# A change to a kernel

A Trainium2 kernel in Tile. Each change is traced through the code before it is run; then its result is given, and at the end why.

## The inputs

From the reference program:

~~~python
D_MODEL = 1024
BATCH = 1
SEQ = 256
DEPTH = 1
MEM_LEN = 256
DA_HEADS = 4
DA_HEAD_DIM = 64
DA_V_DIM = 2 * DA_HEAD_DIM
DA_QK_WIDTH = DA_HEADS * 2 * DA_HEAD_DIM
DA_WIDTH = DA_HEADS * DA_V_DIM
RW_HEADS = 4
RW_HEAD_DIM = 64
RW_WIDTH = RW_HEADS * RW_HEAD_DIM
RW_DECAY_LORA = 64
RW_AAA_LORA = 64
RW_GATE_LORA = 128
RW_COLS = 3 * RW_WIDTH + RW_DECAY_LORA + RW_AAA_LORA + RW_GATE_LORA
MEM_HEADS = 4
MEM_HEAD_DIM = 64
MEM_WIDTH = MEM_HEADS * MEM_HEAD_DIM
D_MIX = DA_WIDTH + RW_WIDTH + MEM_WIDTH
D_IN = 2 * DA_QK_WIDTH + DA_WIDTH + RW_COLS + MEM_WIDTH
Q_BLOCK = 128
N_GROUPS = 4
EXPERTS_PER_GROUP = 4
N_EXPERTS = N_GROUPS * EXPERTS_PER_GROUP
TOP_K_IN_GROUP = 2
D_EXPERT = 512
RMS_EPS = 1e-6
RW_GN_EPS = 64e-5
MASK_VALUE = -1e30
DEPTH_2 = 2
HEAD_DIM = 64
N_HEADS = D_MODEL // HEAD_DIM
A_HEADS = N_HEADS // 2
A_BRANCHES = ((128, 1), (512, 4), (2048, 16))
B_HEADS = N_HEADS - A_HEADS
B_Q_RANK = D_MODEL // 4
IDX_HEADS = 8
IDX_DIM = 32
TOPK_MAX = 256
def setup_inputs(seed=0):
    out = dict(first_inputs(seed))
    for name, value in second_inputs(seed + 1).items():
        if name != "x":
            out[name + "_2"] = value
    return out
def setup_inputs(seed=0):
    import zlib
    import numpy as np
    out = dict(_drawn_inputs(seed))
    spreads = {}
    factors = {'da_lambda_q2': 2.722,
     'da_lambda_k2': 22.514,
     'rw_w2': 22.561,
     'rw_k_k': 23.313,
     'rw_k_a': 3.92,
     'rw_gn_w': 18.435,
     'rw_gn_b': 29.231,
     'mem_norm': 7.357,
     'mem_q_norm': 7.652,
     'mem_k_norm': 8.0,
     'b_group_router': 15.965,
     'b_expert_router': 30.75,
     'final_g_2': 23.823,
     'hyb_cq_g_2': 49.007,
     'swa_sinks_2': 11.321,
     'da_q_norm': 8.0,
     'da_k_norm': 5.717,
     'da_lambda_q1': 46.376,
     'da_lambda_k1': 64.0,
     'da_subln': 6.274,
     'ffn_norm': 6.031,
     'norm_g_2': 2.695,
     'rel_bias_table_2': 3.867}
    for name, (base, spread) in spreads.items():
        noise = np.random.default_rng([zlib.crc32(name.encode()), seed]).standard_normal(out[name].shape)
        drawn = base * np.exp(spread * noise) if base else spread * noise
        out[name] = jnp.asarray(drawn.astype(out[name].dtype))
    for name, factor in factors.items():
        out[name] = (out[name] * factor).astype(out[name].dtype)
    return out
~~~

## The kernel

This version passes the check below. Parts that the changes do not touch are left out, as marked.

~~~python
import itertools
import math
from contextlib import ExitStack, contextmanager
import numpy as np
import concourse.bacc as _bacc
import concourse.bass as bass
import concourse.tile as _tile
from concourse import mybir
from concourse.bass_utils import run_bass_kernel_spmd as _run
F32 = mybir.dt.float32
F32R = mybir.dt.float32r
BF16 = mybir.dt.bfloat16
I32 = mybir.dt.int32
# ... lines 14 to 19 left out
T = 256
# ... lines 21 to 23 left out
class Net:
    def __init__(self, ctx, tc, I):
        self.ctx, self.tc, self.nc, self.I = ctx, tc, tc.nc, I
        nc = self.nc
        self.const = ctx.enter_context(tc.tile_pool(name="const", bufs=1))
        self.wk = ctx.enter_context(tc.tile_pool(name="wk", bufs=2))
        self.dram = ctx.enter_context(tc.tile_pool(name="dram", bufs=1, space=DRAM))
        self.raw0 = ctx.enter_context(tc.tile_pool(name="raw0", bufs=RAW))
# ... lines 32 to 38 left out
    def banks(self, **count):
        self.nbank = count
        with self.tc.tile_pool(name=self.nm("pp"), bufs=1, space=PSUM) as self.pp:
# ... lines 42 to 50 left out
    def setup(self):
        nc = self.nc
        self.ident = self.const.tile([128, 128], F32, name="ident")
# ... lines 54 to 56 left out
        self.mhalf = self.const.tile([128, 1], F32, name="mhalf")
        nc.gpsimd.memset(self.mhalf, -0.5)
        self.cols = self.const.tile([128, NCOL], F32, name="cols")
        nc.scalar.dma_start(self.cols, self.I["cols"])
# ... lines 61 to 66 left out
        r = next(self.ring).tile([128, 4096], F32, name=self.nm("raw"), tag="raw")
# ... lines 68 to 72 left out
        hi = self.wsp.tile([128, 1024], F32R, name=self.nm("wh"), tag="wh")
# ... lines 74 to 87 left out
    def prep(self, h, gain):
        nc = self.nc
        xh = self.wk.tile([128, 8, T], F32R, name=self.nm("xh"), tag="xh", bufs=1)
        xl = self.wk.tile([128, 8, T], F32R, name=self.nm("xl"), tag="xl", bufs=1)
        rs = []
        for t in range(2):
            for a in range(2):
# ... lines 95 to 102 left out
                dh = xh[:, a * 4:a * 4 + 4, t * 128:(t + 1) * 128]
                nc.scalar.copy(dh, xf)
                nc.vector.tensor_sub(xl[:, a * 4:a * 4 + 4, t * 128:(t + 1) * 128], xf, dh.bitcast(F32))
# ... lines 106 to 109 left out
        return xh, xl, rs
    def proj2(self, w, ncol, xh, xl, first):
# ... lines 112 to 115 left out
        def one(t, k):
# ... lines 117 to 119 left out
            self.mm3(out[t][:, :ncol], (xh[:, k, ts], xl[:, k, ts]), (hi[:, s], lo[:, s]), k == 0, k == 7)
# ... lines 121 to 134 left out
                pools += [st.enter_context(self.tc.tile_pool(name=self.nm("raw"), bufs=extra))] * extra
# ... lines 136 to 140 left out
    def phase(self):
        with self.tc.tile_pool(name=self.nm("ph"), bufs=2) as p:
            self.ph = p
# ... lines 144 to 146 left out
    def ffn(self, h, idx):
        nc = self.nc
        xh, xl, rs = self.prep(h, f"ffn_g{idx}")
        hh = self.ph.tile([128, 22, T], F32R, name=self.nm("hh"), tag="hh", bufs=1)
        hl = self.ph.tile([128, 22, T], F32R, name=self.nm("hl"), tag="hl", bufs=1)
        wsrc = self.I[f"ffn{idx}"]
        for j in range(6):
            n = 512 if j < 5 else 256
            if j < 5:
                wg = self.load(wsrc[2 * j])
                g = self.proj2(wg, 512, xh, xl, j == 0)
                wu = self.load(wsrc[2 * j + 1])
                u = self.proj2(wu, 512, xh, xl, j == 0)
            else:
                wgu = self.load(wsrc[10])
                g = self.proj2(wgu[:, :2048], 256, xh, xl, False)
                u = self.proj2(wgu[:, 2048:], 256, xh, xl, False)
            for t in range(2):
                s = self.ph.tile([128, 512], F32, name=self.nm("s"), tag="s")
                nc.scalar.activation(s[:, :n], g[t][:, :n], AF.Silu, scale=rs[t])
                m = self.ph.tile([128, 512], F32, name=self.nm("m"), tag="m")
# ... lines 168 to 173 left out
                nc.scalar.copy(dh, p3)
                nc.vector.tensor_sub(hl[:, 4 * j:4 * j + n // 128, t * 128:(t + 1) * 128], p3, dh.bitcast(F32))
        y = [[self.acc(), self.acc()] for _ in range(2)]
        hn = h
        for b in range(6):
            nk = 4 if b < 5 else 2
            wd = self.load(wsrc[11 + b][:, :nk * 1024])
            parts = [self.split(wd[:, i * 1024:(i + 1) * 1024]) for i in range(nk)]
            def one(t, i, a):
                k = 4 * b + i
                ts = slice(t * 128, (t + 1) * 128)
                s = slice(a * 512, (a + 1) * 512)
                self.mm3(y[t][a], (hh[:, k, ts], hl[:, k, ts]), (parts[i][0][:, s], parts[i][1][:, s]), k == 0, k == 21)
            if b < 5:
                for i in range(nk):
                    for t in range(2):
                        for a in range(2):
                            one(t, i, a)
            else:
                for t in range(2):
                    for a in range(2):
                        for i in range(nk):
                            one(t, i, a)
                        s = slice(a * 512, (a + 1) * 512)
# ... lines 198 to 211 stand in the diff
        src = bass.AP(v.tensor, v.offset + h0 * BL, [[1, 128], [BL, 4], [1, T]])
        self.nc.scalar.dma_start(b, src)
        return b
    def row_bc(self, cols):
        nc = self.nc
        ps = self.trp()
        for t in range(2):
            nc.tensor.transpose(ps[:, t * 128:(t + 1) * 128], cols[t].to_broadcast([128, 128]), self.ident)
        bc = self.wk.tile([128, T], F32, name=self.nm("bc"), tag="bc", bufs=2)
        nc.scalar.copy(bc, ps[:, :T])
        return bc
    def by_k(self, w, n, nk=8):
        kk = 1024 // n
        ps = [self.split(w[:, k * n:min(k + kk, nk) * n]) for k in range(0, nk, kk)]
        def get(k, c0, c1):
            hi, lo = ps[k // kk]
            s = slice((k % kk) * n + c0, (k % kk) * n + c1)
            return hi[:, s], lo[:, s]
        return get
    def by_col(self, w, c, nk=8):
        hi, lo = self.split(w[:, c * nk * 128:(c + 1) * nk * 128])
        def get(k, c0, c1):
            return hi[:, k * 128 + c0:k * 128 + c1], lo[:, k * 128 + c0:k * 128 + c1]
        return get
    def projT(self, get, xh, xl, nk=8, c0=0):
        ps = self.acc()
        for k in range(nk):
            self.mm3(ps[:, :T], get(k, c0, c0 + 128), (xh[:, k, :], xl[:, k, :]), k == 0, k == nk - 1)
        return ps
    def projN(self, get, c0, n, xh, xl):
        out = [self.acc(), self.acc()]
        for k in range(8):
            for t in range(2):
                ts = slice(t * 128, (t + 1) * 128)
                self.mm3(out[t][:, :n], (xh[:, k, ts], xl[:, k, ts]), get(k, c0, c0 + n), k == 0, k == 7)
        return out
    def attn_scores(self, qT, kT, biases, sink=None, raw=False):
        nc, wk = self.nc, self.ph
        out, dens = [], []
        for e in range(2):
            r = slice(64 * e, 64 * e + 64)
            ps = self.acc()
            nc.tensor.matmul(ps[:, 0:128], qT[r, 0:128], kT[r, 0:128], start=True, stop=True)
            nc.tensor.matmul(ps[:, 128:384], qT[r, 128:256], kT[r, :], start=True, stop=True)
# ... lines 256 to 274 left out
    def attn_out(self, s2, v, vcol, oh, ol, j):
        nc, wk = self.nc, self.ph
# ... lines 277 to 287 left out
        nc.scalar.copy(oh[:, j, :], po[:, :T])
        nc.vector.tensor_sub(ol[:, j, :], po[:, :T], oh[:, j, :].bitcast(F32))
# ... lines 290 to 296 left out
    def out_proj(self, wsrc, oh, ol, h):
# ... lines 298 to 300 left out
        for b in range(2):
            wd = self.load(wsrc[b])
            parts = [self.split(wd[:, i * 1024:(i + 1) * 1024]) for i in range(4)]
            def one(t, i, a):
# ... lines 305 to 307 left out
                self.mm3(y[t][a], (oh[:, k, ts], ol[:, k, ts]), (parts[i][0][:, s], parts[i][1][:, s]), k == 0, k == 7)
# ... lines 309 to 321 left out
    def o_tiles(self):
        return [self.ph.tile([128, 8, T], F32R, name=self.nm("o" + c), tag="o" + c, bufs=1) for c in "hl"]
    def evac_rows(self, ps, bc, scale, tag, bufs):
        x = self.ph.tile([128, T], F32, name=self.nm(tag), tag=tag, bufs=bufs)
        self.nc.vector.scalar_tensor_tensor(x, ps[:, :T], scale, bc, OP.mult, OP.mult)
# ... lines 327 to 329 left out
    def swa(self, h):
        nc = self.nc
        W = self.I["swa"]
        xh, xl, rs = self.prep(h, "swa_g")
        bc = self.row_bc(rs)
        w0 = self.load(W[0])
        kT = [self.evac_rows(self.projT(self.by_col(w0, i), xh, xl), bc, 1.0, "kT", 2) for i in range(2)]
        v = self.natural(self.projN(self.by_col(w0, 2), 0, 128, xh, xl), 128, rs, "vs")
        oh, ol = self.o_tiles()
        raws, bias = {}, {}
        def first(j):
# ... lines 341 to 343 left out
            if c == 0:
                raws[g] = self.load(W[1 + g])
            qT = self.evac_rows(self.projT(self.by_col(raws[g], c), xh, xl), bc, 0.125, "qT", 2)
            return self.attn_scores(qT, kT[g], [self.head_bias(bias[0], 2 * (j % 2) + e) for e in range(2)],
                                    self.col("sinks", 2 * j, 2))
        self.staggered(8, first, lambda j, s2: self.attn_out(s2, v, [64 * (j // 4)] * 2, oh, ol, j))
        return self.out_proj(W[3:5], oh, ol, h)
    def natural(self, ps, n, rs, tag):
        out = []
        for t in range(2):
            x = self.sb([n], tag) if tag in ("dq", "dk", "dv", "mq", "mkv") else self.ph.tile(
# ... lines 355 to 358 left out
    def hyb(self, h):
        nc, wk = self.nc, self.ph
        W = self.I["hyb"]
# ... lines 362 to 365 left out
        xh, xl, rs = self.prep(h, "hyb_g")
        bc = self.row_bc(rs)
        w0 = self.load(self.I["hyb_c"])
        cw = self.natural(self.projN(self.by_k(w0, 264), 0, 264, xh, xl), 264, rs, "cw")
        kiT = self.evac_rows(self.projT(self.by_col(w0[:, 8 * 264:], 0), xh, xl), bc, 1.0, "kiT", 1)
        wq = self.load(self.I["hyb_q"])
# ... lines 372 to 430 left out
        oh, ol = self.o_tiles()
        va = self.natural(self.projN(self.by_k(self.load(W[0]), 512), 0, 512, xh, xl), 512, rs, "va")
        raws, bias = {}, {}
        def first_a(j):
            if j % 2 == 0:
                raws[0] = self.load(W[1 + j // 2])
                bias[0] = self.load_bias(2 * j)
            c = 2 * (j % 2)
            qT = self.evac_rows(self.projT(self.by_col(raws[0], c), xh, xl), bc, 0.125, "qa", 2)
            kT = self.evac_rows(self.projT(self.by_col(raws[0], c + 1), xh, xl), bc, 1.0, "ka", 2)
            return self.attn_scores(qT, kT, [self.head_bias(bias[0], c + e) for e in range(2)])
        self.staggered(4, first_a, lambda j, s2: self.attn_out(s2, va, [128 * j, 128 * j + 64], oh, ol, j))
        vb = self.natural(self.projN(self.by_k(self.load(W[3]), 512), 0, 512, xh, xl), 512, rs, "va")
        def first_b(j):
            if j == 0:
                raws[0] = self.load(W[4])
            if j % 2 == 0:
                bias[0] = self.load_bias(8 + 2 * j)
            kT = self.evac_rows(self.projT(self.by_col(raws[0], j), xh, xl), bc, 1.0, "ka", 2)
            bb = []
            for e in range(2):
                t = wk.tile([128, 384], F32, name=self.nm("bb"), tag="bb", bufs=3)
                for (b, sl, _), hb in zip(blocks, self.head_bias(bias[0], 2 * (j % 2) + e)):
                    nc.gpsimd.tensor_tensor(t[:, sl], hb, madd[:, sl], OP.add)
                bb.append((t[:, :128], t[:, 128:]))
            return self.attn_scores(qb[j], kT, bb)
        self.staggered(4, first_b, lambda j, s2: self.attn_out(s2, vb, [128 * j, 128 * j + 64], oh, ol, 4 + j))
        return self.out_proj(W[5:7], oh, ol, h)
    def mixers(self, x):
        nc, wk = self.nc, self.ph
# ... lines 461 to 471 stand in the diff
        kT = self.heads_T(nat(1, "dk"), 4, self.k1("dak_g"), 1.0, "dkT")
        v = nat(2, "dv")
        qm = self.natural(self.projN(self.by_k(self.load(self.I["win_m"]), 256), 0, 256, xh, xl), 256, rs, "mq")
        m = next(self.ring).tile([128, 4096], F32, name=self.nm("mem"), tag="raw")
        mem = [m[:, :D], m[:, D:2 * D]]
        for t in range(2):
            nc.sync.dma_start(mem[t], self.I["mem"][t * 128:(t + 1) * 128])
        mh, ml, ms = self.prep(mem, "mem_g")
# ... lines 480 to 486 stand in the diff
            for t in range(2):
                nc.tensor.transpose(ps[:, j * 256 + t * 128:j * 256 + t * 128 + 128],
                                    Y[:, 4 * t + 2 * j:4 * t + 2 * j + 2, :], self.ident)
        p3 = ps.rearrange("p (j t) -> p j t", j=2)
        nc.scalar.copy(oh[:, 4:6, :], p3)
        nc.vector.tensor_sub(ol[:, 4:6, :], p3, oh[:, 4:6, :].bitcast(F32))
        return self.out_proj(self.I["wout"], oh, ol, x)
    def k1(self, name, i=0, n=None):
        o, w = COLS1[name]
        return self.c1[:, o + i:o + i + (w if n is None else n)]
    def sb(self, shape, tag, bufs=1, cls="a"):
        n = int(np.prod(shape))
        for size, count in CLASSES[cls]:
            if n <= size:
                t = self.ph.tile([128, size], F32, name=self.nm(tag), tag=f"{cls}{size}", bufs=count)[:, :n]
                if len(shape) == 2:
                    return t.rearrange("p (a b) -> p a b", a=shape[0])
                if len(shape) == 3:
                    return t.rearrange("p (a b c) -> p a b c", a=shape[0], b=shape[1])
                return t
    def rwkv_inputs(self, W, xh, xl, bc):
        nc = self.nc
        out = [self.sb([2, T], "mix", cls="r") for _ in range(4)]
        for i in range(8):
            if i % 4 == 0:
                raw = self.load(W[i // 4])
            ps = self.projT(self.by_col(raw, i % 4), xh, xl)
            cur = self.sb([T + 1], "cur", cls="r")
            nc.gpsimd.memset(cur[:, 0:1], 0.0)
            nc.vector.tensor_tensor(cur[:, 1:], ps[:, :T], bc, OP.mult)
            d = self.sb([T], "shd", cls="r")
            nc.vector.tensor_sub(d, cur[:, :T], cur[:, 1:])
            nc.vector.scalar_tensor_tensor(out[i // 2][:, i % 2, :], d, self.k1("mu", i, 1), cur[:, 1:],
                                           OP.mult, OP.add)
        return out
    def rwkv(self, rw):
        nc = self.nc
        sb = lambda shape, tag, bufs=1: self.sb(shape, tag, cls="r")
        mm, tr = nc.tensor.matmul, nc.tensor.transpose
        r, k, v = rw[0], rw[1], rw[2]
        xwa, xg = rw[3][:, 0, :], rw[3][:, 1, :]
        wa2, g2 = self.k1("wa2"), self.k1("g2")
# ... lines 529 to 532 left out
        nc.vector.tensor_scalar(half[:, 0:6], self.k1("wa0k"), 0.5, None, OP.mult)
# ... lines 534 to 536 left out
        for t in range(2):
            mm(gps[:, t * 256:t * 256 + 256], xg[:, t * 128:t * 128 + 128], g2, start=True, stop=True)
# ... lines 539 to 542 left out
        for hp in range(2):
            nc.vector.tensor_scalar(kk[:, hp, :], k[:, hp, :], self.k1("kk_g", hp, 1), None, OP.mult)
            nc.scalar.activation(sq[:, hp, :], kk[:, hp, :], AF.Square)
            for t in range(2):
                mm(ssp[:, t * 4 + hp * 2:t * 4 + hp * 2 + 2], sq[:, hp, t * 128:t * 128 + 128], self.k1("bsel"),
# ... lines 548 to 557 left out
        for hp in range(2):
            zp, ap = self.rkb(), self.rkb()
            mm(zp[:, :T], wa2[0:64, hp * 128:hp * 128 + 128], xwa[0:64], start=True, stop=True)
            mm(ap[:, :T], wa2[64:128, hp * 128:hp * 128 + 128], xwa[64:128], start=True, stop=True)
# ... lines 562 to 564 left out
            S, A, K = sg[:, hp, :], a[:, hp, :], kk[:, hp, :]
# ... lines 566 to 572 left out
            nc.vector.tensor_tensor_scan(wx.rearrange("p c t -> p (c t)"), dec.rearrange("p c t -> p (c t)"),
                                         self.k1("reset"), 0.0, OP.mult, OP.add)
# ... lines 575 to 577 left out
            nc.scalar.activation(A, ap[:, :T], AF.Tanh, bias=half[:, 2 + hp:3 + hp], scale=0.5)
            nc.vector.tensor_tensor(K, ip[:, :T], K, OP.mult)
            nc.vector.tensor_scalar(S, A, -1.0, half[:, 4 + hp:5 + hp], OP.add, OP.mult)
            nc.vector.tensor_scalar(A, A, -0.5, -0.5, OP.mult, OP.add)
# ... lines 582 to 584 left out
            nc.vector.tensor_tensor(A, A, K, OP.mult)
            nc.vector.tensor_tensor(c4(nb[:, hp, :]), c4(A), IW, OP.mult)
            nc.vector.tensor_tensor(c4(kt[:, hp, :]), c4(kn[:, hp, :]), IW, OP.mult)
            nc.vector.scalar_tensor_tensor(bo[:, hp, :], r[:, hp, :], self.k1("rk_g", hp, 1), kn[:, hp, :],
                                           OP.mult, OP.mult)
        tiles = lambda z: [z[:, 0, :], z[:, 1, :]]
# ... lines 591 to 593 left out
        for t in range(2):
            for hp in range(2):
                mm(bp[:, t * 4 + hp * 2:t * 4 + hp * 2 + 2], bon[hp][:, t * 128:t * 128 + 128], self.k1("bsel"),
# ... lines 597 to 599 left out
        maskkr = self.k1("maskkr").unsqueeze(1).to_broadcast([128, 4, 128])
# ... lines 601 to 613 left out
        m64 = lambda name, n=8: self.k1(name).unsqueeze(1).to_broadcast([128, n, 64])
# ... lines 615 to 632 left out
        def chunk_mm(ps, lhsT, rhs, n=64, more=None, half=None):
# ... lines 634 to 642 left out
        ps = self.rkb()
# ... lines 644 to 646 left out
        N0T, X, XT = sb([8, 64], "N0T"), sb([8, 64], "X"), sb([8, 64], "XT")
# ... lines 648 to 686 left out
        for par in range(2):
# ... lines 688 to 701 left out
            nc.vector.tensor_tensor(MT[:, par::2], pm.rearrange("p (t h) c -> p t h c", t=2),
                                    self.k1("eye").unsqueeze(1).unsqueeze(1).to_broadcast([128, 2, 2, 64]), OP.add)
# ... lines 704 to 708 left out
        ps = self.rkb()
        p3 = chunk_mm(ps, CR[:, :, 64:], Vn, more=(NR[:, :, 64:], Uv))
        Y = sb([8, 64], "Y")
        nc.scalar.copy(Y, p3)
        S = [None, DW[:, 0]]
# ... lines 714 to 724 left out
        for e in range(2):
# ... lines 726 to 732 left out
            yv = Y.rearrange("p (i e) c -> p i e c", e=2)
# ... lines 734 to 736 left out
        nc.vector.tensor_reduce(mean, Y, AX.X, OP.add)
        nc.vector.tensor_scalar(mean, mean, 1.0 / 64, None, OP.mult)
        b64 = lambda z: z.unsqueeze(2).to_broadcast([128, 8, 64])
        nc.vector.tensor_tensor(Y, Y, b64(mean), OP.subtract)
        sq = sb([8, 64], "Ysq")
        nc.scalar.activation(sq, Y, AF.Square, scale=0.125)
# ... lines 743 to 745 left out
        nc.vector.tensor_tensor(Y, Y, b64(var), OP.mult)
        row = lambda name: self.k1(name).rearrange("p (h c) -> p h c", h=4).unsqueeze(1).to_broadcast([128, 2, 4, 64])
        y4 = Y.rearrange("p (t h) c -> p t h c", t=2)
        nc.vector.tensor_tensor(y4, y4, row("gn_w"), OP.mult)
        nc.gpsimd.tensor_tensor(Vn, Vn, b64(bonus), OP.mult)
        nc.vector.tensor_tensor(y4, y4, row("gn_b"), OP.add)
        nc.vector.tensor_tensor(Y, Y, Vn, OP.add)
        nc.vector.tensor_tensor(Y, Y, g.rearrange("p t (h c) -> p (t h) c", h=4), OP.mult)
        return Y
    def head_norm(self, x, nh, out, eps=1e-6):
        nc = self.nc
        sq = self.sb([512], "hsq", 1)
        n = nh * 64
        nc.scalar.activation(sq[:, :n], x, AF.Square, scale=0.125)
        ss = self.sb([8], "hss", 2)
        v = lambda z: z.rearrange("p (h c) -> p h c", c=64)
        nc.vector.tensor_reduce(ss[:, :nh], v(sq[:, :n]), AX.X, OP.add)
        self.rstd(ss[:, :nh], eps, out=ss[:, :nh])
        nc.vector.tensor_tensor(v(out), v(x), ss[:, :nh].unsqueeze(2).to_broadcast([128, nh, 64]), OP.mult)
    def heads_T(self, xs, nj, gain, scale, tag):
        nc = self.nc
        out = self.sb([nj, T], tag, 1)
        for t in range(2):
            self.head_norm(xs[t], 2 * nj, xs[t])
            ps = self.trp()
            for j in range(nj):
                nc.tensor.transpose(ps[:, j * 128:j * 128 + 128], xs[t][:, j * 128:j * 128 + 128], self.ident)
            nc.vector.tensor_scalar(out[:, :, t * 128:t * 128 + 128],
# ... lines 774 to 781 stand in the diff
            nc.gpsimd.affine_select(dist[:, sl], dist[:, sl], pattern=[[-1, n]], compare_op=OP.is_ge, fill=1.0e33,
                                    base=128 * b, channel_multiplier=1)
# ... lines 784 to 790 stand in the diff
        nc.vector.tensor_tensor(nlam, ls[:, 1:2], ls[:, 0:1], OP.subtract)
        nc.vector.tensor_scalar(nlam, nlam, -(0.8 - 0.6 * math.exp(0.0)), None, OP.add)
        parts = ((0, slice(0, 128)), (1, slice(128, 384)))
        po = [None, None]
        def first(h):
            bias = sb([384], "dbias", 2)
            nc.vector.tensor_scalar(bias, dist, -(2.0 ** (-8.0 * (h + 1) / 4)), None, OP.mult)
            bb = (bias[:, 0:128], bias[:, 128:])
            s, den = self.attn_scores(qT[:, h], kT[:, h], [bb, bb], raw=True)
            nc.vector.tensor_scalar(den[1], den[1], nlam, None, OP.mult)
            for b, sl in parts:
                nc.vector.tensor_scalar(s[1][:, sl], s[1][:, sl], den[1][:, b:b + 1], None, OP.mult)
                nc.vector.scalar_tensor_tensor(s[0][:, sl], s[0][:, sl], den[0][:, b:b + 1], s[1][:, sl],
                                               OP.mult, OP.add)
            return s[0]
        def second(h, s):
            pt = self.trp()
            for i in range(3):
                nc.tensor.transpose(pt[:, i * 128:(i + 1) * 128], s[:, i * 128:(i + 1) * 128], self.ident)
            pT = sb([384], "pT", 2)
            nc.scalar.copy(pT, pt[:, :384])
            hs = slice(128 * h, 128 * h + 128)
            if h == 0:
                po[:] = [self.acc(), self.acc()]
            nc.tensor.matmul(po[0][:, hs], pT[:, 0:128], v[0][:, hs], start=True, stop=True)
            nc.tensor.matmul(po[1][:, hs], pT[:, 128:256], v[0][:, hs], start=True, stop=False)
            nc.tensor.matmul(po[1][:, hs], pT[:, 256:384], v[1][:, hs], start=False, stop=True)
        self.staggered(4, first, second)
        for t in range(2):
            o = sb([512], "do", 1)
# ... lines 821 to 832 left out
            nc.vector.tensor_scalar(xf, ps.rearrange("p (h t) -> p h t", h=4), self.k1("subln"),
                                    1.0 - (0.8 - 0.6 * math.exp(0.0)), OP.mult, OP.mult)
            ts = slice(t * 128, t * 128 + 128)
            nc.scalar.copy(oh[:, 0:4, ts], xf)
            nc.vector.tensor_sub(ol[:, 0:4, ts], xf, oh[:, 0:4, ts].bitcast(F32))
    def mem_attn(self, qm, mkv, oh, ol):
        nc, sb = self.nc, self.sb
        qT = self.heads_T(qm, 2, self.k1("memq_g"), 0.125, "mqT")
        kT = self.heads_T([m[:, :256] for m in mkv], 2, self.k1("memk_g"), 1.0, "mkT")
        def first(j):
            out = []
            for e in range(2):
# ... lines 845 to 848 left out
                for t in range(2):
                    sl = slice(t * 256, t * 256 + 256)
                    nc.tensor.matmul(ps[:, sl], qT[r, j, t * 128:t * 128 + 128], kT[r, j, :], start=True, stop=True)
# ... lines 852 to 855 left out
                nc.vector.reciprocal(den, den)
                for t in range(2):
                    sl = slice(t * 256, t * 256 + 256)
                    nc.vector.tensor_scalar(s[:, sl], s[:, sl], den[:, t:t + 1], None, OP.mult)
                out.append(s)
            return out
        def second(j, s2):
            po = self.acc()
            for e in range(2):
                r = slice(64 * e, 64 * e + 64)
                pt = self.trp()
                for kb in range(2):
                    for t in range(2):
                        nc.tensor.transpose(pt[:, kb * 256 + t * 128:kb * 256 + t * 128 + 128],
                                            s2[e][:, t * 256 + kb * 128:t * 256 + kb * 128 + 128], self.ident)
                pT = sb([512], "mpT", 2)
                nc.scalar.copy(pT, pt)
                c = 256 + 128 * j + 64 * e
                for kb in range(2):
                    nc.tensor.matmul(po[r, :T], mkv[kb][:, c:c + 64], pT[:, kb * 256:kb * 256 + 256],
                                     start=kb == 0, stop=kb == 1)
            nc.scalar.copy(oh[:, 6 + j, :], po[:, :T])
            nc.vector.tensor_sub(ol[:, 6 + j, :], po[:, :T], oh[:, 6 + j, :].bitcast(F32))
        self.staggered(2, first, second)
# ... lines 880 to 887 stand in the diff
                  for n in ("rh", "rl"))
        rw = ck("router").rearrange("p (k n) -> p k n", k=8)
        nc.scalar.copy(rh, rw)
        nc.gpsimd.tensor_tensor(rl, rw, rh.bitcast(F32), OP.subtract)
        xh, xl, rs = self.prep(h, "moe_g")
        L = st([2, 20], "L")
        ps = self.trp()
        for k in range(8):
            self.mm3(ps[:20, :T], (rh[:, k, :], rl[:, k, :]), (xh[:, k, :], xl[:, k, :]), k == 0, k == 7)
        lt = wk.tile([128, 512], F32, name="lt", tag="es", bufs=1)[:, :T]
        nc.scalar.copy(lt[:20], ps[:20, :T])
        ps = self.trp()
        for t in range(2):
            tr(ps[:, t * 32:t * 32 + 20], lt[:20, t * 128:(t + 1) * 128], self.ident[:20, :20])
            nc.vector.scalar_tensor_tensor(L[:, t, :], ps[:, t * 32:t * 32 + 20], rs[t], ck("rbias"), OP.mult, OP.add)
        nh = [wk.tile([128, D], F32R, name=self.nm("nh"), tag="nh", bufs=2) for _ in range(2)]
        nl = [wk.tile([128, D], F32R, name=self.nm("nl"), tag="nl", bufs=2) for _ in range(2)]
        self.moe_rows = (nh, nl)
        for t in range(2):
            for a in range(2):
                s = slice(a * 512, a * 512 + 512)
                xn = wk.tile([128, 512], F32, name=self.nm("xn"), tag="yf", bufs=2)
                nc.scalar.activation(xn, h[t][:, s], AF.Copy, scale=rs[t])
                nc.scalar.copy(nh[t][:, s], xn)
                nc.gpsimd.tensor_tensor(nl[t][:, s], xn, nh[t][:, s].bitcast(F32), OP.subtract)
        tt, red = nc.vector.tensor_tensor, nc.vector.tensor_reduce
        bc = lambda z, *s: z.to_broadcast([128] + list(s))
        key = ck("key4").unsqueeze(1)
        def first_max(x, tag):
            m, eq, km = st([2, 1], tag + "m"), st([2, 4], tag + "e"), st([2, 1], tag + "k")
            red(m, x, AX.X, OP.max)
            tt(eq, x, bc(m, 2, 4), OP.is_equal)
            tt(eq, eq, bc(key, 2, 4), OP.mult)
            red(km, eq, AX.X, OP.max)
            o = st([2, 4], tag + "o")
            tt(o, bc(key, 2, 4), bc(km, 2, 4), OP.is_equal)
# ... lines 924 to 927 left out
        tt(ge, gl, bc(gm, 2, 4), OP.subtract)
# ... lines 929 to 932 left out
        tt(el4, L[:, :, 4:20].rearrange("p t (g e) -> p t g e", g=4), bc(og.unsqueeze(3), 2, 4, 4), OP.mult)
# ... lines 934 to 941 left out
        ogb = bc(og.unsqueeze(3), 2, 4, 4)
        tt(Mk, bc(gm4.unsqueeze(2), 2, 4, 4), ogb, OP.mult)
        M2, G2 = Mk.rearrange("p t g e -> p t (g e)"), G.rearrange("p t g e -> p t (g e)")
        ps = self.trp()
# ... lines 946 to 948 left out
        pos = st([2, 16], "pos")
        p3 = ps[:, 0:32].rearrange("p (t e) -> p t e", t=2)
        nc.vector.scalar_tensor_tensor(pos, p3, 1.0, M2, OP.add, OP.mult)
        nc.vector.tensor_scalar(pos, pos, -1.0, None, OP.add)
        iota = ck("iota").unsqueeze(1)
        def places(q):
            P = wk.tile([128, 2, 256], F32R, name=self.nm("P"), tag="P", bufs=2)
            for t in range(2):
                tt(P[:, t, :].rearrange("p (e s) -> p e s", e=4), bc(pos[:, t, 4 * q:4 * q + 4].unsqueeze(2), 4, 64),
                   bc(iota, 4, 64), OP.is_equal)
            return P
        def gather(q, P):
            xe = self.wk.tile([128, 8, 256], F32, name=self.nm("xe"), tag="xh" if q % 2 == 0 else "xl", bufs=1)
            for k in range(0, 8, 2):
# ... lines 963 to 972 left out
                else:
                    nc.vector.tensor_tensor(xe[:, k:k + 2, :], ps.rearrange("p (k s) -> p k s", k=2),
                                            bc(self.col("moe_g", k, 2).unsqueeze(2), 2, 256), OP.mult)
# ... lines 976 to 986 left out
        tt(gw, o1, bc(w1, 2, 4), OP.mult)
        tt(o2, o2, bc(ex, 2, 4), OP.mult)
        tt(gw, gw, o2, OP.add)
        tt(G, bc(gw.unsqueeze(2), 2, 4, 4), ogb, OP.mult)
        over = wk.tile([128, 2, 16], F32, name="over", tag="over", bufs=1)
        nc.vector.scalar_tensor_tensor(over, pos, float(SLOTS), G2, OP.is_ge, OP.mult)
        big = st([2], "big")
        nc.vector.tensor_reduce(big[:, 0:1], pos.rearrange("p t e -> p (t e)"), AX.X, OP.max)
        tb = self.trp()
        tr(tb[:1, :128], big[:, 0:1], self.ident)
        flag = wk.tile([1, 2], I32, name="flag", tag="flag", bufs=1)
# ... lines 998 to 1001 left out
        W = self.I["moe"]
        y = [[self.acc(), self.acc()] for _ in range(2)]
        def first(p):
# ... lines 1005 to 1009 left out
            for b in range(4):
                w = self.load(W[6 * p + b])
# ... lines 1012 to 1043 left out
        def second(p, kept):
            hT, PT, gate = kept
            po = [self.trp(), self.trp()]
            for b in range(2):
                w = self.load(W[6 * p + 4 + b])
# ... lines 1049 to 1075 left out
    def moe_overflow(self, h):
# ... lines 1077 to 1080 left out
        with tc.If(n >= SLOTS):
            with tc.tile_pool(name="over", bufs=1) as p:
# ... lines 1083 to 1095 left out
                with tc.For_i(0, 8) as pair:
                    for e in range(2):
                        w = []
                        for b in range(6):
                            wj = p.tile([128, 2048], F32, name=f"ow{e}{b}", tag=f"ow{b}")
                            src = self.I["moe"][bass.ds(pair * 6 + b, 1)].rearrange("a p n -> (a p) n")
# ... lines 1102 to 1105 left out
                        for t in range(2):
# ... lines 1107 to 1114 left out
                            hd = p.tile([128, 512], F32, name=f"oh{e}{t}", tag="oh")
# ... lines 1116 to 1131 left out
                                                               OP.mult, OP.add)
    def final(self, h, out):
        nc, wk = self.nc, self.ph
        fg = wk.tile([128, D], F32, name="fg", bufs=1)
        nc.scalar.dma_start(fg, self.I["final_g"])
        for t in range(2):
            sq = wk.tile([128, D], F32, name=self.nm("fsq"), tag="fsq")
            ss = self.wk.tile([128, 1], F32, name=self.nm("ss"), tag="ss", bufs=4)
            nc.scalar.activation(sq, h[t], AF.Square, scale=1.0 / 32, accum_out=ss)
            r = self.rstd(ss, 1e-6)
            nc.vector.scalar_tensor_tensor(sq, h[t], r, fg, OP.mult, OP.mult)
            nc.sync.dma_start(out[t * 128:(t + 1) * 128], sq)
    def run(self, out):
        nc = self.nc
        h = self.new_h()
        for t in range(2):
            nc.sync.dma_start(h[t], self.I["x"][t * 128:(t + 1) * 128])
        with self.banks(acc=4, tr=2, rk=2), self.weights(0, 3), self.phase():
            h = self.mixers(h)
        with self.banks(acc=6, tr=2), self.phase():
            with self.weights(5, 0):
                h = self.moe(h)
            ahead = [self.load(self.I["ffn0"][i]) for i in range(RAW)]
            self.moe_overflow(h)
# ... lines 1156 to 1162 stand in the diff
            for i in (1, 2):
                with self.phase():
                    h = self.ffn(h, i)
            with self.phase():
                h = self.swa(h)
            with self.phase():
                h = self.ffn(h, 3)
            with self.phase():
                self.final(h, out)
SLOTS = 64
COLSM = {}
NCM = 0
for _n, _w in (("router", 160), ("rbias", 20), ("key4", 4), ("iota", 64), ("tri", 128), ("ones", 128)):
    COLSM[_n] = (NCM, _w)
    NCM += _w
COLS = {}
NCOL = 0
CLASSES = {"r": ((8, 8), (128, 2), (260, 4), (512, 14), (1024, 5)),
           "a": ((8, 12), (128, 1), (260, 2), (384, 3), (512, 9), (1024, 2))}
BL = 384
def _add(name, n):
    global NCOL
    COLS[name] = (NCOL, n)
    NCOL += n
for _i in range(4):
    _add(f"ffn_g{_i}", 8)
_add("hyb_g", 8)
_add("cq_g", 2)
for _n in ("attn_g", "mem_g", "moe_g"):
    _add(_n, 8)
_add("swa_g", 8)
_add("sinks", 16)
# ... lines 1195 to 1201 stand in the diff
    NC1 += _w
def _blk(w, c0, n):
    k = w.shape[0] // 128
    return w[:, c0:c0 + n].reshape(k, 128, n).transpose(1, 0, 2).reshape(128, k * n)
def _cols(*ws):
    return np.concatenate([_blk(w, c, 128) for w in ws for c in range(0, w.shape[1], 128)], 1)
def pack_ffn(w1, w3, w2):
    out = []
    for j in range(5):
        out.append(_blk(w1, 512 * j, 512))
        out.append(_blk(w3, 512 * j, 512))
    out.append(np.concatenate([_blk(w1, 2560, 256), _blk(w3, 2560, 256)], 1))
    for b in range(5):
        out.append(_blk(w2[512 * b:512 * b + 512], 0, 1024))
    last = _blk(w2[2560:], 0, 1024)
    out.append(np.concatenate([last, np.zeros_like(last)], 1))
    return np.ascontiguousarray(np.stack(out))
def bias_const():
    d = np.arange(BL) - 127
    df = np.maximum(d, 1).astype(np.float32)
    big = 16 + (np.log(df / np.float32(16)) / np.float32(math.log(128.0)) * np.float32(16)).astype(np.int32)
    bucket = np.where(d < 16, np.maximum(d, 0), np.minimum(big, 31))
    onehot = (bucket[None, :] == np.arange(32)[:, None]).astype(np.float32)
    c = (d <= 128).astype(np.int32) + (d % 4 == 0) + (d % 16 == 0)
    ok = d >= 0
    rows = np.empty((32, BL), np.float32)
    rows[:8] = np.where(ok & (c > 0), np.log(np.maximum(c, 1).astype(np.float32)), -1e30)
    rows[8:16] = np.where(ok, 0.0, -1e30)
    rows[16:] = np.where(ok & (d <= 127), 0.0, -1e30)
    return onehot, rows
def colvec(v):
    return np.asarray(v).reshape(-1, 128).T
def cols1(X):
    c = np.zeros((128, NC1), np.float32)
    def put(name, arr):
        o, n = COLS1[name]
        arr = np.asarray(arr)
        if arr.ndim == 1:
            arr = np.tile(arr[None], (128, 1))
        assert arr.shape == (128, n), (name, arr.shape)
        c[:, o:o + n] = arr
    f = lambda k: X[k][0]
    put("mu", colvec(f("rw_mu")))
    put("wa0k", np.concatenate([colvec(f("rw_w0")), colvec(f("rw_a0")), colvec(f("rw_k_a"))], 1))
    put("kk_g", colvec(f("rw_k_k")))
    put("rk_g", colvec(f("rw_r_k")))
    put("daq_g", colvec(f("da_q_norm")))
    put("dak_g", colvec(f("da_k_norm")))
    put("subln", colvec(f("da_subln")))
    put("memq_g", np.tile(f("mem_q_norm"), 2)[:, None])
# ... lines 1252 to 1258 stand in the diff
    m = np.arange(64)[None]
    q = p % 64
    one = lambda z: z.astype(np.float32)
    put("bsel", one(p // 64 == np.arange(2)[None]))
    put("maskkr", one(np.concatenate([q < m, q <= m], 1)))
    put("bd8", one(q // 8 == m // 8))
    put("low8", one((q // 8 == m // 8) & (m < q)))
    put("eye", one(q == m))
    for b in (16, 32, 64):
        put(f"off{b}", one((q // b == m // b) & (2 * q // b != 2 * m // b)))
    put("reset", one(np.arange(260) % 65 == 0))
    return c
def pack(X):
    X = {k: np.asarray(v) for k, v in X.items()}
    A = {}
    c = np.zeros((128, NCOL), np.float32)
    def put(name, arr):
        o, n = COLS[name]
        assert arr.shape[1] == n, (name, arr.shape)
        c[:arr.shape[0], o:o + n] = arr
    for i in range(4):
        l, s = divmod(i, 2)
        A[f"ffn{i}"] = pack_ffn(X["ffn_w1_2"][l, s], X["ffn_w3_2"][l, s], X["ffn_w2_2"][l, s])
        put(f"ffn_g{i}", colvec(X["norm_g_2"][l, 2 * s]))
    tab = X["rel_bias_table_2"]
    A["bconst"] = np.concatenate([*bias_const(), tab, tab], 1).astype(np.float32)
    w = X["swa_w_in_2"][0]
    k0, k1, vv = w[:, 1024:1088], w[:, 1088:1152], w[:, 1152:]
    b0 = np.concatenate([k0, k0, k1, k1, vv, np.zeros_like(vv)], 1)
    wo = X["swa_w_out_2"][0]
    A["swa"] = np.stack([_cols(b0), _cols(w[:, :512]), _cols(w[:, 512:1024]),
                         _blk(wo[:512], 0, 1024), _blk(wo[512:], 0, 1024)])
    put("swa_g", colvec(X["norm_g_2"][1, 1]))
    put("sinks", np.tile(X["swa_sinks_2"][0][None], (128, 1)))
    w = X["hyb_w_in_2"][0]
    qa, ka, va, cq, kb, vb, ki, wi = np.split(w, np.cumsum([512, 512, 512, 256, 512, 512, 32]), axis=1)
    wo = X["hyb_w_out_2"][0]
    A["hyb"] = np.stack([_blk(va, 0, 512),
                         *[_cols(qa[:, c:c + 128], ka[:, c:c + 128], qa[:, c + 128:c + 256], ka[:, c + 128:c + 256])
                           for c in (0, 256)],
                         _blk(vb, 0, 512), _cols(kb), _blk(wo[:512], 0, 1024), _blk(wo[512:], 0, 1024)])
    A["hyb_c"] = np.concatenate([_blk(np.concatenate([cq, wi], 1), 0, 264), _cols(np.concatenate([ki] * 4, 1))], 1)
    A["hyb_q"] = _blk(np.concatenate([X["hyb_wq_b_2"][0], X["hyb_wq_idx_2"][0]], 1), 0, 768)
    put("hyb_g", colvec(X["norm_g_2"][0, 1]))
    put("cq_g", colvec(X["hyb_cq_g_2"][0]))
    put("attn_g", colvec(X["attn_norm"][0]))
    put("mem_g", colvec(X["mem_norm"][0]))
    put("moe_g", colvec(X["ffn_norm"][0]))
    A["cols1"] = cols1(X)
    w = X["w_in"][0]
    A["win"] = np.stack([_cols(w[:, 1536:2048]), _cols(w[:, 2048:2560])] + [_blk(w, c, 512) for c in (0, 512, 1024)])
    A["win_m"] = _blk(w, 2560, 256)
    A["memkv"] = _blk(X["w_mem_kv"][0], 0, 512)
# ... lines 1312 to 1317 stand in the diff
    rb = np.concatenate([X["b_group_router"][0], X["b_expert_router"][0]])
    p = np.arange(128)
    for name, arr in (("router", _blk(rw, 0, 20)), ("rbias", np.tile(rb[None], (128, 1))),
                      ("key4", np.tile(np.float32([[4, 3, 2, 1]]), (128, 1))),
                      ("iota", np.tile(np.arange(64, dtype=np.float32)[None], (128, 1))),
                      ("tri", (p[:, None] < p[None]).astype(np.float32)), ("ones", np.ones((128, 128), np.float32))):
        o, n = COLSM[name]
        m[:, o:o + n] = arr
    A["colsm"] = m
    blocks = []
    for p in range(8):
        gu = [np.concatenate([X["w_e_gate"][0, e], X["w_e_up"][0, e]], 1) for e in (2 * p, 2 * p + 1)]
        dn = [X["w_e_down"][0, e] for e in (2 * p, 2 * p + 1)]
        for ws in (gu, dn):
            blocks += [np.concatenate([_blk(w[c:c + 256], 0, 1024) for w in ws], 1)
                       for c in range(0, ws[0].shape[0], 256)]
    A["moe"] = np.stack(blocks)
    A["final_g"] = np.tile(X["final_g_2"][None], (128, 1))
    A["x"] = X["x"][0]
    A["mem"] = X["mem"][0]
    A["cols"] = c
    return A
def kernel(**inputs):
    arrays = {k: np.ascontiguousarray(v) for k, v in pack(inputs).items()}
    nc = _bacc.Bacc("TRN2", target_bir_lowering=False, num_devices=1)
    I = {k: nc.dram_tensor(f"in_{k}", list(v.shape), mybir.dt.from_np(v.dtype), kind="ExternalInput").ap()
         for k, v in arrays.items()}
    out = nc.dram_tensor("out", [T, D], F32, kind="ExternalOutput").ap()
    with _tile.TileContext(nc, schedule_with_timeline_sim=True) as tc, ExitStack() as ctx:
        Net(ctx, tc, I).run(out)
    r = _run(nc, [{f"in_{k}": v for k, v in arrays.items()}], core_ids=[0])
    return r.results[0]["out"].reshape(1, T, D)
~~~

## The check

Each version is built for the chip and then run in the instruction-level simulator with its race detector on. The run must end, and the outputs must be finite and agree with the reference within bounds. A version can fail by a data race, a semaphore race, a deadlock, NaN or inf, wrong values, a read of memory that it has not written, or a refusal by the build. The simulator fills memory that was never written with NaN and refuses most reads of bytes that still belong to an earlier tile. Tile gives a tile its slot at its first write; tiles of one tag take their slots in the order in which the code first writes them, while other ready work may be reordered; a deadlock over slots is found when the kernel is built.

## Change 1, to the kernel above

~~~diff
--- before.py
+++ after.py
@@ -198,14 +198,15 @@
                         nc.vector.scalar_tensor_tensor(hn[t][:, s], y[t][a], 0.5, h[t][:, s], OP.mult, OP.add)
         return hn
     def bias_vectors(self):
-        nc, wk = self.nc, self.ph
-        oh = wk.tile([32, 3 * BL], F32, name="bias_const", bufs=1)
-        nc.scalar.dma_start(oh[:, :2 * BL + 32], self.I["bconst"])
+        nc = self.nc
+        oh = self.sb([1024], "bias_const")[:32, :2 * BL + 32]
+        nc.scalar.dma_start(oh, self.I["bconst"])
         ps = self.trp()
-        nc.tensor.matmul(ps[:32, :BL], oh[:, 2 * BL:2 * BL + 32], oh[:, :BL], start=True, stop=True)
-        nc.vector.tensor_add(oh[:, 2 * BL:], ps[:32, :BL], oh[:, BL:2 * BL])
+        nc.tensor.matmul(ps[:32, :BL], oh[:, 2 * BL:], oh[:, :BL], start=True, stop=True)
+        rows = oh[:, BL:2 * BL]
+        nc.vector.tensor_add(rows, ps[:32, :BL], rows)
         self.bvec = self.dram.tile([32, BL], F32, name="bvec")
-        nc.scalar.dma_start(self.bvec, oh[:, 2 * BL:])
+        nc.scalar.dma_start(self.bvec, rows)
     def load_bias(self, h0):
         b = self.ph.tile([128, 4, T], F32, name=self.nm("bias"), tag="bias", bufs=2)
         v = self.bvec
@@ -461,11 +462,11 @@
         c1 = wk.tile([128, NC1], F32, name="c1", tag="c1", bufs=1)
         nc.scalar.dma_start(c1, self.I["cols1"])
         self.c1 = c1
-        pos = wk.tile([128, 2 + T], I32, name="pos", tag="pos", bufs=1)
-        nc.scalar.dma_start(pos, self.I["pos"])
+        self.cm = self.const.tile([128, NCM], F32, name="cm")
         xh, xl, rs = self.prep(x, "attn_g")
         bc = self.row_bc(rs)
         W = self.I["win"]
+        nc.scalar.dma_start(self.cm, self.I["colsm"])
         Y = self.rwkv(self.rwkv_inputs(W, xh, xl, bc))
         nat = lambda i, tag: self.natural(self.projN(self.by_k(self.load(W[2 + i]), 512), 0, 512, xh, xl), 512, rs, tag)
         qT = self.heads_T(nat(0, "dq"), 4, self.k1("daq_g"), 0.125, "dqT")
@@ -480,7 +481,8 @@
         mkv = self.natural(self.projN(self.by_k(self.load(self.I["memkv"]), 512), 0, 512, mh, ml), 512, ms, "mkv")
         oh = self.wk.tile([128, 8, T], F32R, name=self.nm("oh"), tag="xh", bufs=1)
         ol = self.wk.tile([128, 8, T], F32R, name=self.nm("ol"), tag="xl", bufs=1)
-        self.diff_attn(qT, kT, v, pos, oh, ol)
+        self.bias_vectors()
+        self.diff_attn(qT, kT, v, oh, ol)
         self.mem_attn(qm, mkv, oh, ol)
         ps = self.trp()
         for j in range(2):
@@ -774,8 +776,12 @@
                                     ps[:, :nj * 128].rearrange("p (j t) -> p j t", j=nj), gain, scale,
                                     OP.mult, OP.mult)
         return out
-    def diff_attn(self, qT, kT, v, pos, oh, ol):
+    def diff_attn(self, qT, kT, v, oh, ol):
         nc, sb = self.nc, self.sb
+        pos = sb([2 + T], "pos").bitcast(I32)
+        nc.scalar.dma_start(pos, self.I["pos"])
+        lam = sb([256], "lam")
+        nc.scalar.dma_start(lam, self.I["lam"])
         dist = sb([384], "dist")
         for b, sl, n in ((0, slice(0, 128), 128), (1, slice(128, 384), 256)):
             nc.vector.tensor_tensor(dist[:, sl], pos[:, b:b + 1].to_broadcast([128, n]), pos[:, 2:2 + n], OP.subtract)
@@ -784,7 +790,7 @@
         ls = sb([2], "ls")
         lj = sb([64], "lj")
         for i in range(2):
-            nc.vector.tensor_tensor_reduce(lj, self.k1("lam", 128 * i, 64), self.k1("lam", 128 * i + 64, 64), 1.0, 0.0,
+            nc.vector.tensor_tensor_reduce(lj, lam[:, 128 * i:128 * i + 64], lam[:, 128 * i + 64:128 * i + 128], 1.0, 0.0,
                                            OP.mult, OP.add, ls[:, i:i + 1])
         nc.scalar.activation(ls, ls, AF.Exp)
         nlam = sb([1], "nlam")
@@ -880,8 +886,7 @@
     def moe(self, h):
         nc, wk = self.nc, self.ph
         mm, tr = nc.tensor.matmul, nc.tensor.transpose
-        cm = wk.tile([128, NCM], F32, name="cm", tag="cm", bufs=1)
-        nc.scalar.dma_start(cm, self.I["colsm"])
+        cm = self.cm
         ck = lambda n: cm[:, COLSM[n][0]:COLSM[n][0] + COLSM[n][1]]
         st = lambda shape, tag: wk.tile([128] + shape, F32, name=self.nm(tag), tag=tag, bufs=1)
         rh, rl = (wk.tile([128, 512], F32R, name=n, tag="yr", bufs=4)[:, :160].rearrange("p (k n) -> p k n", k=8)
@@ -1156,7 +1161,6 @@
         self.ahead = ahead
         with self.banks(acc=6, tr=2), self.weights(1, 5):
             with self.phase():
-                self.bias_vectors()
                 h = self.ffn(h, 0)
             with self.phase():
                 h = self.hyb(h)
@@ -1195,7 +1199,7 @@
 COLS1 = {}
 NC1 = 0
 for _n, _w in (("mu", 8), ("wa0k", 6), ("kk_g", 2), ("rk_g", 2), ("daq_g", 1), ("dak_g", 1), ("subln", 1),
-               ("memq_g", 1), ("memk_g", 1), ("bsel", 2), ("wa2", 256), ("g2", 256), ("lam", 256), ("gn_w", 256),
+               ("memq_g", 1), ("memk_g", 1), ("bsel", 2), ("wa2", 256), ("g2", 256), ("gn_w", 256),
                ("gn_b", 256), ("maskkr", 128), ("low8", 64), ("bd8", 64), ("eye", 64), ("off16", 64), ("off32", 64),
                ("off64", 64), ("reset", 260)):
     COLS1[_n] = (NC1, _w)
@@ -1252,7 +1256,6 @@
     put("memk_g", np.tile(f("mem_k_norm"), 2)[:, None])
     put("wa2", np.concatenate([f("rw_w2"), f("rw_a2")], 0))
     put("g2", f("rw_g2"))
-    put("lam", np.concatenate([f("da_lambda_q1"), f("da_lambda_k1"), f("da_lambda_q2"), f("da_lambda_k2")]))
     put("gn_w", f("rw_gn_w"))
     put("gn_b", f("rw_gn_b"))
     p = np.arange(128)[:, None]
@@ -1312,6 +1315,8 @@
     wo = X["w_out"][0]
     A["wout"] = np.stack([_blk(wo[:512], 0, 1024), _blk(wo[512:], 0, 1024)])
     ps = X["positions"][0]
+    lam = np.concatenate([X[f"da_lambda_{n}"][0] for n in ("q1", "k1", "q2", "k2")])
+    A["lam"] = np.tile(lam[None], (128, 1))
     A["pos"] = np.concatenate([ps.reshape(2, 128).T, np.tile(ps[None], (128, 1))], 1).astype(np.int32)
     m = np.zeros((128, NCM), np.float32)
     rw = np.concatenate([X["w_group_router"][0], X["w_expert_router"][0]], 1)
~~~

### Trace

1. Hunks in order.
- `bias_vectors`: `oh` moves from its own `ph` tile to `self.sb([1024], "bias_const")[:32, :800]`, tag `a1024`; the sum goes in place into `rows = oh[:, BL:2*BL]`; `bvec` is stored from `rows`.
- `mixers` head: `pos` tile and its DMA removed; `self.cm` made in `const`; its DMA issued after `row_bc`.
- `mixers` tail: `bias_vectors()` is called after `oh`/`ol` are declared, before `diff_attn`.
- `diff_attn`: new `pos = sb([258])` and `lam = sb([256])`, each with a DMA.
- `tensor_tensor_reduce` reads `lam` instead of `k1("lam")`.
- `moe`: `cm = self.cm`.
- `run`: the old `bias_vectors()` call removed.
- `COLS1` and `cols1` lose `"lam"`; `pack` gains `A["lam"]`.

2. Data in `bias_vectors`. `BL = 384`, so `oh` is [32, 800]. `bconst` is onehot 384 + rows 384 + `tab, tab`; the old DMA wrote `oh[:, :2*BL+32]`, the same 800 columns. The stationary operand `oh[:, 768:]` is now 32 columns, equal to the old `oh[:, 768:800]`. `tensor_add(rows, ps[:32, :BL], rows)` has one PSUM input and one SBUF input, with output exactly on the SBUF input. The matmul reads columns 0:384 and 768:800, not 384:768. The DMA covers every byte later read. `bvec` gets the same values, and its reader `load_bias` runs in `hyb` and `swa`, later in program order. The `trp` pool exists here: `banks(acc=4, tr=2, rk=2)`.

3. Which tag does the new `oh` take? `sb` defaults to `cls="a"`; `n = 1024` passes over sizes 8, 128, 260, 384, 512 and matches `(1024, 2)`. The tile is allocated with `tag=f"{cls}{size}"`, so the tag is `a1024` with `bufs=2`. The string `"bias_const"` only feeds the name. Every class-a request with 512 < n <= 1024 in this phase shares those two slots.

4. Who else uses `a1024` in `mixers`? `heads_T` has `out = self.sb([nj, T], tag, 1)`. The third argument is `bufs`, which `sb` ignores in favour of `count`; `cls` stays `"a"`.
- `qT = self.heads_T(nat(0, "dq"), 4, ...)`: n = 4 × 256 = 1024, tag `a1024`, first slot.
- `kT = self.heads_T(nat(1, "dk"), 4, ...)`: n = 1024, tag `a1024`, second slot.
- `natural` for `"dq"`, `"dk"`, `"dv"`, `"mkv"` asks 512 and `"mq"` 256, other tags. `mem_attn` has nj = 2, n = 512. `rwkv` uses `cls="r"`.
The count 2 in `CLASSES["a"]` matches exactly `qT` and `kT`.

5. Order of first writes on `a1024`: `qT` (in `heads_T`, `tensor_scalar(out[:, :, t*128:...])`), then `kT`, then `nc.scalar.dma_start(oh, self.I["bconst"])`. Tiles of one tag are first written in code order, so the `bias_const` tile cannot go ahead of `qT` and `kT`. It needs one of the two released. Their readers are in `diff_attn`: `self.attn_scores(qT[:, h], kT[:, h], [bb, bb], raw=True)` for h = 0..3. Both stay live until the score matmuls of h = 3. The third tile therefore gets its slot only after head 3's scores.

6. Does waiting that long close a cycle, or can the work just be deferred? Reordering of ready work is allowed, so queue position on ScalarE or TensorE does not settle it by itself. The link to test is the PSUM tile. `bias_vectors` does `ps = self.trp()` and first writes it with `matmul(ps[:32, :BL], oh[:, 2*BL:], oh[:, :BL])`, which waits on the `oh` DMA, which waits on step 5. In code order this write precedes `pt = self.trp()` in `second(h, s)` and its transposes. The body of `trp` is left out; if all `trp` tiles carry one tag, `pt` of h = 0 cannot be first written before the bias matmul; if they rotate over two tags, one of the first two later `trp` tiles shares the bias tile's tag and is held the same way. So `second(0)` or `second(1)` is blocked until head 3's scores have run.

7. Can `first(0..3)` reach head 3's score matmuls with `second` blocked? Resources by head:
- `a384` has 3 slots. `dist = sb([384])` holds one until `bias` for h = 3 is formed. `bias = sb([384], "dbias", 2)` and `pT = sb([384], "pT", 2)` share the other two. `staggered` is left out; with any interleaving, `pT` of head 0 is written in code before `bias` of head 3 (and before head 2's with a lag of one). `nc.scalar.copy(pT, pt[:, :384])` needs the blocked `pt`, so later `bias` tiles on `a384` cannot be first written.
- The score matmuls need `ps = self.acc()`, two per head, from 4 banks. Heads 0 and 1 can be evacuated. Head 2's and head 3's banks are evacuated only with their `bias`. In addition `po[:] = [self.acc(), self.acc()]` in `second(0)` is first written by `matmul(po[0][:, hs], pT[:, 0:128], ...)`, which needs `pT`, and stands in code before the later heads' `acc` tiles.
- With `po` written before head 3's score tiles in the acc order, head 3's matmuls wait on `pT`, on `pt`, on the bias matmul, on the `oh` DMA, on release of `qT` or `kT`, which waits on head 3's matmuls. That is a cycle. If only `pt` of h = 1 is blocked, `po` is written and keeps two of four banks; `pT` of head 1 blocks `bias` for head 3 at the latest, and with lag one head 2 can still finish and free its banks, a narrower case that depends on the unseen tagging.

8. `a260`, 2 slots. `qm` is two `"mq"` tiles of n = 256, which fall in `(260, 2)` and fill both slots. The new `pos` (n = 258) and `lam` (n = 256) also fall in `a260`. `qm` is read only in `mem_attn`: `self.heads_T(qm, 2, ...)`, after `diff_attn` in code. `pos` needs a `qm` tile released. That `heads_T` calls `head_norm`, with `sq = self.sb([512], "hsq", 1)` and `ss = self.sb([8], "hss", 2)`. `ss` is tag `a8`, first written in code after `ls = sb([2])` and `nlam`, also `a8`. `ls` is written by `tensor_tensor_reduce(lj, lam[...], ...)`, which needs `lam`, which needs an `a260` slot. The cycle: `lam` waits for `qm` release, `qm` is normalised through `ss`, `ss` follows `ls` in tag order, `ls` needs `lam`. Every link stands in printed lines, so this one does not depend on `trp` or `staggered`.

9. Remaining places. `self.cm` is written by its DMA in `mixers` before any `ck` read in `moe`; NCM = 504 columns, about 2 KiB per partition added to `const`, while `pos`, 256 columns of `c1` and the old `cm` leave their phases. The total cannot be formed. `A["lam"]` keeps the order q1, k1, q2, k2, and slices 0:64 with 64:128, 128:192 with 192:256 match the old offsets. The bitcast makes `pos` int32 like its source, so the ScalarE DMA does not cast.

10. Weighing. Values and shapes are preserved. The slot cycle on `a260` through `a8` (step 8) holds on every schedule; the cycle on `a1024` (steps 5 to 7) is likely too. A deadlock over slots is found at build, before any simulated fault. The version is expected to fail as a deadlock.

Verdict before the run: it deadlocks (chance of passing: 4 in 100).

### Result

The version deadlocked.

~~~text
DeadlockException: Deadlock detected!
Tile bias_const_261_1583 (needed by I-1584, InstDMACopy from kernel.py::203) is waiting for a slot of tag 'a1024' of pool 'ph_5' (bufs=2); all of that tag's slots are held by dkT_200_1293, dqT_180_1194.
Tile pos_263_1590 (needed by I-1591, InstDMACopy from kernel.py::782) is waiting for a slot of tag 'a260' of pool 'ph_5' (bufs=2); all of that tag's slots are held by mq_227_1452, mq_228_1454.
Tile raw_460_2342 (needed by I-2343, InstDMACopy from kernel.py::68) is waiting for a slot of tag 'raw' of pool 'raw0' (bufs=3); all of that tag's slots are held by raw_370_1948, raw_379_2014, raw_459_2332.
Tile wh_377_1962 (needed by I-1964, InstTensorCopy from kernel.py::75) is waiting for a slot of tag 'wh' of pool 'wsp_4' (bufs=3); all of that tag's slots are held by wh_371_1950, wh_373_1954, wh_375_1958.
If the tiles on a line above must be live at the same time, raise bufs= for their tag or give some of them another tag.
  line 1351, in kernel: with _tile.TileContext(nc, schedule_with_timeline_sim=True) as tc, ExitStack() as ctx:
~~~

## Trying a fix

Step 8 found the a260 fault: pos_263_1590 waits on mq_227_1452 and mq_228_1454. Steps 3 to 5 found the a1024 wait of bias_const_261_1583 on dqT_180_1194 and dkT_200_1293. The raw and wh lines likely follow. A repair needs slots free by then: class r after rwkv.

~~~diff
--- before.py
+++ after.py
@@ -200,5 +200,5 @@
     def bias_vectors(self):
         nc = self.nc
-        oh = self.sb([1024], "bias_const")[:32, :2 * BL + 32]
+        oh = self.sb([1024], "bias_const", cls="r")[:32, :2 * BL + 32]
         nc.scalar.dma_start(oh, self.I["bconst"])
         ps = self.trp()
@@ -779,7 +779,7 @@
     def diff_attn(self, qT, kT, v, oh, ol):
         nc, sb = self.nc, self.sb
-        pos = sb([2 + T], "pos").bitcast(I32)
+        pos = sb([2 + T], "pos", cls="r").bitcast(I32)
         nc.scalar.dma_start(pos, self.I["pos"])
-        lam = sb([256], "lam")
+        lam = sb([256], "lam", cls="r")
         nc.scalar.dma_start(lam, self.I["lam"])
         dist = sb([384], "dist")
~~~

The three tiles move to r1024 (5 slots) and r260 (4 slots). The rwkv tiles there precede them and need nothing later; only Y, in r512, visibly outlives rwkv. Class r is already reserved, so these tiles add no space. Remaining risks are an r tile kept alive in a left-out line and the 2016 bytes per partition of self.cm in const, which could overfill a later phase. Both look small. Chance of passing: 86 in 100.

The patched version passed the check.

The run confirms that every tile gets a slot and the values agree; it was in the simulator, not on a chip. The patch cures the fault and keeps the whole change, but the loads of `pos` and `lam` now wait for earlier `r260` tiles, such as `cur` and `d` of `rwkv_inputs`, to be released; whether the load of `bias_const` waits for an `r1024` slot rests on left-out lines. "Class r is already reserved" shows in print for `r260` through `cur`; for `r1024` it rests on left-out lines. No run tested the `r1024` or `r260` move alone.

## Why change 1 failed

The rule comes from the code and the stated check: `sb` tags by size, `tag=f"{cls}{size}"`, tiles of one tag are first written in code order, and a tile beyond the tag's count waits for an earlier one to be released. If that release depends on the waiting tile, the build deadlocks.

In the starting kernel `pos` had its own tag, `lam` lay in `c1`, and `bias_const` had its own tile in a later phase.

On a chip. The build stops while the instructions are being ordered, so no program exists and nothing reaches a chip.

The trace in hindsight. Step 8 decided it: the chain from `pos` and `lam` through `qm`, `ss` and `ls` stands in printed lines. Steps 3 to 5 gave the `a1024` holders exactly.

Step 7 is false at "Heads 0 and 1 can be evacuated": their `bias` is formed from `dist`, which is formed from `pos`, so no head gets a `bias`, and by the step's own premise a bank is evacuated only with its `bias`. For the same reason step 7 is false at "`po` is written and keeps two of four banks", since `po` needs `pT` of head 0, and at "head 2 can still finish and free its banks".

Steps 6 and 7 rested on left-out lines (`trp`, `acc`, `staggered`, the rest of `attn_scores`). The result confirms the `a1024` wait but not that it is a cycle of its own. The patched version moves all three tiles at once, so it does not settle that either.

To carry over. When a change moves a tile to a tag that other tiles share, as `sb` does by size, list that tag's live holders at the new first write against its slot count. If it is full, follow each holder's last reader back through data and tag order to see whether it depends on the new tile. The build deadlocks if that holds for every holder.
